# A change to a kernel

A Trainium2 kernel in Tile for eight cores. Each change is traced through the code before it is run; then its result is given, and at the end why.

## The inputs

From the reference program:

~~~python
D_MODEL = 1024
BATCH = 1
SEQ = 512
DEPTH = 1
DEC_BATCH = 1
DEC_SEQ = 1024
PAST_LEN = 128
HEAD_DIM = 64
H_A = 8
KV_A = 2
G_A = H_A // KV_A
H_B = 8
KV_B = 2
G_B = H_B // KV_B
D_A = H_A * HEAD_DIM
D_B = H_B * HEAD_DIM
D_MIX = D_A + D_B
IN_COLS = (H_A + 2 * KV_A + H_B + 2 * KV_B) * HEAD_DIM
WINDOW = 128
BLOCK = 128
KSPAN = BLOCK + 2 * WINDOW
NUM_BUCKETS = 32
MAX_DISTANCE = 128
GRID_W = 64
ROPE_THETA = 10000.0
AX_PAIRS = HEAD_DIM // 4
N_EXPERTS = 16
CAPACITY_FACTOR = 2
D_EXPERT = 512
D_PLE = 256
EPS = 1e-6
NEG = -1e30
kernel_name = "hymba_hybrid_encoder_ec_moe"
_drawn_inputs = setup_float32
def setup_float32(seed: int = 0) -> dict:
    key = jax.random.key(0)
    ks = jax.random.split(key, 24)
    f = jnp.float32
    def nrm(k, shape, scale):
        return jax.random.normal(k, shape, f) * scale
    def gain(k, shape):
        return 1.0 + 0.02 * jax.random.normal(k, shape, f)
    return {
        "x_prompt": nrm(ks[0], (BATCH, SEQ, D_MODEL), 1.0),
        "x_sample": nrm(ks[1], (DEC_BATCH, DEC_SEQ, D_MODEL), 1.0),
        "p_prompt": nrm(ks[2], (DEPTH, BATCH, SEQ, D_PLE), 1.0),
        "p_sample": nrm(ks[3], (DEPTH, DEC_BATCH, DEC_SEQ, D_PLE), 1.0),
        "g_attn": gain(ks[4], (DEPTH, D_MODEL)),
        "w_in": nrm(ks[5], (DEPTH, D_MODEL, IN_COLS), D_MODEL ** -0.5),
        "sink_a": nrm(ks[6], (DEPTH, H_A), 0.5),
        "rel_bias": nrm(ks[7], (NUM_BUCKETS, H_A), 0.5),
        "gq_b": gain(ks[8], (DEPTH, HEAD_DIM)),
        "gk_b": gain(ks[9], (DEPTH, HEAD_DIM)),
        "g_out_a": gain(ks[10], (DEPTH, D_A)),
        "g_out_b": gain(ks[11], (DEPTH, D_B)),
        "w_out": nrm(ks[12], (DEPTH, D_MIX, D_MODEL), D_MIX ** -0.5),
        "g_ffn": gain(ks[13], (DEPTH, D_MODEL)),
        "w_router": nrm(ks[14], (DEPTH, D_MODEL, N_EXPERTS), D_MODEL ** -0.5),
        "w_gate": nrm(ks[15], (DEPTH, N_EXPERTS, D_MODEL, D_EXPERT), D_MODEL ** -0.5),
        "w_up": nrm(ks[16], (DEPTH, N_EXPERTS, D_MODEL, D_EXPERT), D_MODEL ** -0.5),
        "w_down": nrm(ks[17], (DEPTH, N_EXPERTS, D_EXPERT, D_MODEL), D_EXPERT ** -0.5),
        "g_ple": gain(ks[18], (DEPTH, D_MODEL)),
        "w_ple_gate": nrm(ks[19], (DEPTH, D_MODEL, D_MODEL), D_MODEL ** -0.5),
        "w_ple_proj": nrm(ks[20], (DEPTH, D_PLE, D_MODEL), D_PLE ** -0.5),
        "g_final": gain(ks[21], (D_MODEL,)),
    }
def setup_float32(seed=0):
    import zlib
    import numpy as np
    out = dict(_drawn_inputs(seed))
    spreads = {}
    factors = {'sink_a': 8.0,
     'gq_b': 4.538,
     'gk_b': 4.208,
     'g_out_a': 4.457,
     'g_out_b': 4.335,
     'g_ffn': 4.518,
     'g_ple': 8.0,
     'g_final': 2.746}
    for name, (base, spread) in spreads.items():
        noise = np.random.default_rng([zlib.crc32(name.encode()), seed]).standard_normal(out[name].shape)
        drawn = base * np.exp(spread * noise) if base else spread * noise
        out[name] = __import__('jax').numpy.asarray(drawn.astype(out[name].dtype))
    for name, factor in factors.items():
        out[name] = (out[name] * factor).astype(out[name].dtype)
    return out
def setup_inputs():
    return {k: jnp.asarray(v).astype(jnp.bfloat16) for k, v in setup_float32(0).items()}
~~~

## The kernel

This version passes the check below. Parts that the changes do not touch are left out, as marked.

~~~python
import numpy as np
from contextlib import ExitStack
import concourse.bass as bass
from concourse import mybir
from concourse.libnrt import PhysicalAddress
from concourse.masks import make_identity
from concourse.replica_groups import get_dma_mask_from_physical, logical_to_physical_core_id
BF = mybir.dt.bfloat16
F16 = mybir.dt.float16
F32 = mybir.dt.float32
OP = mybir.AluOpType
AF = mybir.ActivationFunctionType
AX = mybir.AxisListType
NEG = -1e30
G8 = [list(range(8))]
EPS = 1e-6
def input_shard_spec():
    m = ("core_a", "core_b", "hbm")
    return {
        "x_prompt": (None, m, None),
        "x_sample": (None, m, None),
        "p_prompt": (None, None, m, None),
        "p_sample": (None, None, m, None),
        "w_gate": (None, m, None, None),
        "w_up": (None, m, None, None),
        "w_down": (None, m, None, None),
    }
def _t5_bucket(rel):
    n = np.abs(rel)
    ret = np.where(rel > 0, 16, 0)
    nf = np.maximum(n, 1).astype(np.float32)
    large = 8 + (np.log(nf / np.float32(8)) / np.float32(np.log(16.0)) * np.float32(8)).astype(np.int32)
    large = np.minimum(large, 15)
    return ret + np.where(n < 8, n, large)
# ... lines 35 to 59 left out
def kernel(tc, ins, outs):
    nc = tc.nc
    V, S, PE, GP, SY = nc.vector, nc.scalar, nc.tensor, nc.gpsimd, nc.sync
# ... lines 63 to 68 left out
    FD = nc.dram_tensor("f_dram", [8, 512], BF)
    pid_s = SY.partition_id()
    pid_g = GP.partition_id()
    with ExitStack() as st:
# ... lines 73 to 76 left out
        def C(shape, dt, name, pool=None):
            return (pool or cp).tile(shape, dt, name=name)
        ring, turn = ["pqpqp"], [0]
        def pm(dt=F32, k=None):
            if k is None:
                k = ring[0][turn[0] % len(ring[0])]
                turn[0] += 1
            if k == "a":
                return pacc(dt)
            return {"p": pmp, "q": pmq}[k].tile([128, 512] if dt == F32 else [128, 1024], dt, name="pm" + k)
        def pacc(dt=F32):
            return pap.tile([128, 512] if dt == F32 else [128, 1024], dt, name="pacc")
        class Exchange:
            def __init__(self, outs, n):
                self.cm = tc.collective(replica_groups=G8, shared_outs=outs, sems=n)
                with tc.high_priority():
                    self.cc = self.cm.__enter__()
                self.n, self.i = n, 0
            def send(self, pairs, kind="repeat"):
                sem, tot = self.cc.sems[self.i], 0
                with tc.high_priority():
                    for o, i, pat in pairs:
                        tot += self.cc.remote_dma_broadcast_einops(o, i, remote_sem=sem, **{kind: pat})
                    self.cc.wait_inc(sem, tot, acquire=[o for o, _, _ in pairs])
                self.i += 1
                if self.i == self.n:
                    self.cm.__exit__(None, None, None)
# ... lines 104 to 113 left out
        S.dma_start(out=gr[0:8, :], in_=ins["g_attn"][0].rearrange("(c p) -> c p", p=128))
# ... lines 115 to 143 left out
        V.tensor_tensor(out=pairm[:, 0, :], in0=id32[:, 0:64], in1=id32[:, 64:128], op=OP.add)
        V.tensor_copy(out=pairm[:, 1, :], in_=pairm[:, 0, :])
# ... lines 146 to 153 left out
        def rms_r(dst, ss, n, np_=128, late=False, over=1.0):
            w = ss.shape[-1]
            V.tensor_scalar(out=dst, in0=ss, scalar1=over**2 / n, scalar2=EPS * over**2, op0=OP.mult, op1=OP.add)
            i_ = GP.tensor_tensor(out=dst, in0=dst, in1=mhalf[0:np_, 0:w], op=OP.pow)
            if late:
                tc.keep_in_program_order(i_)
# ... lines 160 to 184 left out
        KB = C([128, 2, 8, 128], F16, "KB", sa)
        KHB = C([128, 2, 8, 128], F16, "KHB", sa)
        KBP = C([128, 2, 8, 64], F16, "KBP", at)
        KHBP = C([128, 2, 8, 64], F16, "KHBP", at)
        VBS = C([128, 8, 2, 130], F16, "VBS", sa)
        KA = C([128, 12, 2, 192], F16, "KA", sa)
        VAS = C([128, 10, 2, 130], F16, "VAS", sa)
        VP = C([128, 12, 2, 130], F16, "VP", at)
# ... lines 193 to 196 left out
        BT = C([128, 8, 384], BF, "BT", at)
# ... lines 198 to 205 left out
        pw = stB.enter_context(tc.sbuf_pool(name="qkvw", bufs=2))
        pg = pm(BF)
        PE.transpose(pg[:, 0:8], gr[0:8, :], idb[0:8, 0:8])
        V.tensor_copy(out=gT[:, 0:8], in_=pg[:, 0:8])
# ... lines 210 to 213 left out
        for hf in range(2):
# ... lines 215 to 218 left out
            xg = pw.tile([128, 512], F32, name="t1")[:].rearrange("p (c n) -> p c n", c=4)
# ... lines 220 to 226 left out
        xg = pw.tile([128, 512], F32, name="t1")[:].rearrange("p (c f n) -> p c f n", c=4, f=2)
        V.tensor_tensor(out=xg[:], in0=pt[:, 0:512].rearrange("p (c f n) -> p c f n", c=4, f=2),
                        in1=gT[:, 0:8].rearrange("p (f c) -> p c f", f=2).unsqueeze(3).to_broadcast([128, 4, 2, 64]), op=OP.mult)
        S.copy(xph[:], xg[:])
        V.tensor_tensor(out=xpl[:], in0=xg[:], in1=xph[:], op=OP.subtract)
# ... lines 232 to 240 left out
        def projS(a, b):
            pS = pm()
            for off, a0 in ((0, a), (256, b)) if b != a + 256 else ((0, a),):
                n = 512 if b == a + 256 else 256
                for c in range(8):
                    PE.matmul(pS[:, off : off + n], xh[:, c, :], win[:, c, a0 : a0 + n], start=(c == 0), stop=False)
                    PE.matmul(pS[:, off : off + n], xl[:, c, :], win[:, c, a0 : a0 + n], start=False, stop=(c == 7))
            vS = pa.tile([128, 512], F32, name="vS%d" % a)
            S.activation(vS[:], pS[:], AF.Copy, scale=rS[:, 0:1])
            return vS
        def projP(a, b):
            pP = pm()
            for c in range(8):
                for i, src in enumerate((xph, xpl)):
                    for j, a0 in enumerate((a, b)):
                        PE.matmul(pP[j * 64 : j * 64 + 64, 0:256], src[:, c % 4, c // 4, :], win[:, c, a0 : a0 + 256],
                                  start=(c == 0 and i == 0), stop=(c == 7 and i == 1))
            vP = pa.tile([128, 256], F32, name="vP%d" % a)
            S.activation(vP[:], pP[:, 0:256], AF.Copy, scale=rP[:, 0:1])
            return vP
        def normrope(val, p0, p1, H, i, nm, extra, dst):
            CT, ST = rope[nm]
# ... lines 263 to 266 left out
            sq = pw.tile([128, 512], F32, name="sq")[p0:p1, 0:w]
            S.activation(sq, val, AF.Square)
            ms = pw.tile([128, 8], F32, name="ms")[p0:p1, 0:H]
# ... lines 270 to 272 left out
            t1 = pw.tile([128, 512], F32, name="t1")[p0:p1, 0:w]
            t2 = pw.tile([128, 512], F32, name="t2")[p0:p1, 0:w]
# ... lines 275 to 284 left out
        for nm, cs in (("S", csS), ("P", csP)):
            CT = C([128, 2, 64], F32, "CT" + nm, pa)
            ST = C([128, 2, 2, 32], F32, "ST" + nm, pa)
# ... lines 288 to 303 left out
        KS_ = {k: C([128, 2, 192], F16, "KS" + k, pa) for k in "AB"}
        VS_ = C([128, 2, 2, 130], F16, "VSs", pa)
        VP_ = C([128, 2, 130], F16, "VPs", pa)
        kcP = pa.tile([128, 2, 128], F16, name="kcP")
        for k, p0 in (("B", 0), ("A", 64)):
            o = 0 if k == "B" else 256
            if k == "B":
                krS = pw.tile([128, 128], F32, name="krS")
                normrope(kvS[:, 0:128], 0, 128, 2, 1, "S", 1.0, krS[:])
                krP = pw.tile([128, 128], F32, name="krP")
                normrope(kvP[0:64, 0:128], 0, 64, 2, 1, "P", 1.0, krP[0:64, :])
                kvs, kvp = krS[:], krP[0:64, :]
            else:
                for src, vd in ((kvS[:].rearrange("p (k w g d) -> p k w g d", k=2, w=2, d=64)[:, :, 1], VS_[:]),
                                (kvP[:].rearrange("p (w g d) -> p w g d", w=2, d=64)[:, 1], VP_[:])):
                    one, hi, lo = (vd[:, :, :, 128:130], vd[:, :, :, 64:128], vd[:, :, :, 0:64]) if len(vd.shape) == 4 else (vd[:, :, 128:130], vd[:, :, 64:128], vd[:, :, 0:64])
                    GP.memset(one, 1.0)
                    GP.tensor_copy(out=hi, in_=src)
                    GP.tensor_tensor(out=lo, in0=src, in1=hi, op=OP.subtract)
# ... lines 323 to 325 left out
            kc = pw.tile([128, 2, 128], F16, name="kc")
# ... lines 327 to 343 left out
        def head_of(u, t):
            return 4 * (u // 2) + (u % 2) + 2 * t
        mres = {}
        hold = [False]
        def fixed(i_):
            if hold[0]:
                tc.keep_in_program_order(i_)
        def maxpass(k, nm):
            smp = nm == "S"
            q2s = (Q2s if smp else Q2p)[k]
            nk = (1024 if smp else 512) if k == "B" else (384 if smp else 320)
            ng = 8 if smp else 4
            pool = sm if smp else pc
            mx = sm.tile([128, 8, 2], F32, name="mx" + k + nm)
            nm16 = sm.tile([128, 8], F16, name="nm16" + k + nm)
            q2 = sm.tile([128, 8, 128], F16, name="q2" + k) if smp else pc.tile([128, 2, 4, 64], F16, name="q2P" + k)
            esk = None if k == "B" else pool.tile([128, 8], F32, name="esk" + nm)
            mres[k + nm] = (q2, esk)
            for u in range(ng):
# ... lines 363 to 384 left out
                if u % 4 == 3:
                    us = slice(u - 3, u + 1)
                    if k == "B" and smp:
                        V.tensor_tensor(out=mx[:, us, 0], in0=mx[:, us, 0], in1=mx[:, us, 1], op=OP.max)
                    if k == "A":
# ... lines 390 to 406 left out
                    if k == "A":
                        dsk = sm.tile([128, 8], F32, name="dsk" + nm)
                        V.tensor_tensor(out=dsk[:, us], in0=(sink8 if smp else sinkP)[:, us], in1=nm16[:, us], op=OP.add)
                        S.activation(esk[:, us], dsk[:, us], AF.Exp)
                yield
        J = C([128, 128], BF, "J", at)
        GP.memset(J[:], 0.0)
        GP.affine_select(out=J[:], in_=J[:], compare_op=OP.not_equal, fill=1.0, base=-127, pattern=[[1, 128]], channel_multiplier=1)
        JA = C([128, 2, 128], BF, "JA", at)
        GP.memset(JA[:], 0.0)
        GP.tensor_copy(out=JA[:, 0, 0:64], in_=J[:, 0:64])
        GP.tensor_copy(out=JA[:, 1, 64:128], in_=J[:, 0:64])
# ... lines 419 to 421 left out
        sb = C([128, 8], BF, "sb", pa)
        SY.dma_start(out=sb[:], in_=ins["sink_a"][0:1, :].to_broadcast([128, 8]))
        GP.tensor_copy(out=sink8[:], in_=sb[:])
        sv = sb[:].rearrange("p (v t b) -> p v t b", t=2, b=2)
        for t in range(2):
            GP.tensor_copy(out=sinkP[t * 64 : t * 64 + 64, :].rearrange("p (v b) -> p v b", b=2), in_=sv[t * 64 : t * 64 + 64, :, t, :])
        def qgroup(k):
            if k == "A":
                qS = projS(0, 256)
                yield
                qP = projP(0, 256)
                yield
            else:
                qS, qP = qB
            for nm, val, H, q2 in (("S", qS, 8, Q2s[k]), ("P", qP, 4, Q2p[k])):
                w = H * 64
                qr = pw.tile([128, 512], F32, name="sq")[:, 0:w]
# ... lines 439 to 443 left out
                q1s = pw.tile([128, 8, 128], F16, name="q1s")[:, 0:H]
# ... lines 445 to 452 left out
                else:
                    pv = pq[:, 0:512].rearrange("p (t b g n) -> p t b g n", t=2, b=2, g=2)
                    for g in range(2):
                        S.copy(Q1P[k][:, g].rearrange("p (b t) n -> p t b n", b=2), pv[:, :, :, g, :])
                yield
        for _ in qgroup("B"):
            pass
        GP.tensor_copy(out=KHB[0:64], in_=KB[0:64])
        GP.tensor_copy(out=KHBP[0:64], in_=KBP[0:64])
# ... lines 462 to 465 left out
        def mainpass(k, nm):
            q2, esk = mres[k + nm]
            smp = nm == "S"
            ng = 8 if smp else 4
            accs = [pacc() for _ in range(3 if smp else 2)]
            if k == "B":
                nkt = 8 if smp else 4
                kl = [128] * nkt
            else:
                nkt = 3
                kl = [128, 128, 128 if smp else 64]
            seen = [False] * len(accs)
            late = []
            for gs in ((0,), (1,)) if smp else ((0, 1),):
                for t in range(nkt):
# ... lines 481 to 483 left out
                    vts = []
                    for gi, g in enumerate(gs):
                        if k == "B":
                            if smp:
# ... lines 488 to 503 left out
                        if k == "A":
                            nq = 128 if smp else 64
                            if not smp or t != 1:
                                PE.matmul(so, mrow[:, 0 if smp else 1, t * 128 : t * 128 + n], E0[:, 0:w], start=False, stop=False, skip_group_check=True)
                            for i in range(4):
# ... lines 509 to 511 left out
                    cnt[0] += 1
                    if k == "B" and smp:
                        e32, eh, el = esets[i_ % 4]
                    else:
                        e32 = pe.tile([128, 512], F32, name="e32")
                        eh = pe.tile([128, 512], F16, name="eh")
                        el = pe.tile([128, 512], F16, name="el")
# ... lines 519 to 524 left out
                    i_ = (GP if on_g else V).tensor_tensor(out=el[0:n, :], in0=e32[0:n, :], in1=eh[0:n, :], op=OP.subtract)
                    if on_g and pin[0]:
                        tc.keep_in_program_order(i_)
                        pin[0] -= 1
                    def av(gs=gs, t=t, n=n, eh=eh, el=el, vts=vts):
                        for i in range(4):
# ... lines 531 to 535 left out
                            c0 = (u % 3) * 130
                            first = not seen[u // 3]
                            seen[u // 3] = True
                            m_ = PE.matmul(a[:, c0 : c0 + 129], eh[0:n, i * 128 : (i + 1) * 128], vt[:, 0:129], start=first, stop=False, skip_group_check=True)
# ... lines 540 to 542 left out
                    late.append(av)
                    if len(late) > (2 if k == "B" and smp else 1):
                        late.pop(0)()
                    yield
            for av in late:
                av()
            b0 = 0 if k == "A" else 1
            op_ = oS[:, b0 * 512 : b0 * 512 + 512].rearrange("p (h d) -> p h d", d=64) if smp else oP[:, b0 * 256 : b0 * 256 + 256].rearrange("p (h d) -> p h d", d=64)
            for b in range(len(accs)):
                u0 = 3 * b
                nu = min(3, ng - u0)
                a3 = accs[b][:, 0 : 130 * nu].rearrange("p (u d) -> p u d", d=130)
                la = pe.tile([128, 3, 64], F32, name="la")
                S.copy(la[:, 0:nu], a3[:, :, 0:64])
                den = pe.tile([128, 4], F32, name="den")
                if esk is not None:
                    V.tensor_tensor(out=den[:, 0:nu], in0=a3[:, :, 128], in1=esk[:, u0 : u0 + nu], op=OP.add)
                    V.reciprocal(den[:, 0:nu], den[:, 0:nu])
                else:
                    V.reciprocal(den[:, 0:nu], a3[:, :, 128])
                V.tensor_tensor(out=la[:, 0:nu], in0=a3[:, :, 64:128], in1=la[:, 0:nu], op=OP.add)
                V.tensor_tensor(out=op_[:, u0 : u0 + nu, :], in0=la[:, 0:nu], in1=den[:, 0:nu].unsqueeze(2).to_broadcast([128, nu, 64]), op=OP.mult)
        sc = stR.enter_context(tc.sbuf_pool(name="at2S", bufs=1, side="right"))
        KWS = C([128, 2, 384], F16, "KWS", sc)
        KHWS = C([128, 2, 384], F16, "KHWS", sc)
        VWS = C([128, 3, 2, 130], F16, "VWS", sc)
        i_ = GP.memset(KHWS[64:128], 0.0)
        tc.keep_in_program_order(i_)
        GP.memset(KHWS[64:65], 1.0)
        SY.dma_start(out=mrow[:].rearrange("p a n -> p (a n)"), in_=m_t[bass.ds(pid_s, 1), :, :].rearrange("o a n -> o (a n)").to_broadcast([128, 768]))
        i_ = GP.tensor_copy(out=KWS[:].rearrange("p g (s n) -> p g s n", s=3), in_=KA[:, bass.ds(pid_g + 1, 3), :, 0:128].rearrange("p s g n -> p g s n"))
        GP.tensor_copy(out=KHWS[0:64], in_=KWS[0:64])
        GP.tensor_copy(out=wo[0:1, 0, 0:1], in_=KWS[0:1, 0, 0:1])
# ... lines 576 to 580 left out
        for _ in range(2):
            next(qA)
        for _ in range(4):
# ... lines 584 to 596 left out
        for _ in mBS:
            pass
        for _ in qA:
# ... lines 600 to 602 left out
        V.tensor_copy(out=gT[:, 8:16], in_=pg[:, 8:16])
        stB.close()
        go = C([128, 1024], BF, "go")
        goP = C([128, 2, 2, 128], BF, "goP")
        gfb = C([128, 1024], BF, "gfb")
        gfP = C([128, 512], BF, "gfP")
        for i, nme in enumerate(("g_out_a", "g_out_b")):
            SY.dma_start(out=go[:, i * 512 : i * 512 + 512], in_=ins[nme][0:1, :].to_broadcast([128, 512]))
            gv = ins[nme][0:1, :].rearrange("o (v t n) -> o t v n", v=2, t=2)
            for t in range(2):
                SY.dma_start(out=goP[t * 64 : t * 64 + 64, i], in_=gv[:, t].to_broadcast([64, 2, 128]))
        SY.dma_start(out=gfb[:], in_=ins["g_ffn"][0:1, :].to_broadcast([128, 1024]))
        for f in range(2):
            SY.dma_start(out=gfP[f * 64 : f * 64 + 64, :], in_=ins["g_ffn"][0:1, f * 512 : f * 512 + 512].to_broadcast([64, 512]))
        mh = C([128, 1024], F16, "mh")
        ml = C([128, 1024], F16, "ml")
        mph = C([128, 512], F16, "mph")
        mpl = C([128, 512], F16, "mpl")
        hbS = C([128, 1024], BF, "hbS")
        hbP = C([128, 512], BF, "hbP")
        pkT = C([48, 192], BF, "pkT")
        sel = C([48, 2], BF, "sel")
        SY.dma_start(out=sel[:], in_=sel_t[bass.ds(pid_s, 1)].rearrange("o p e -> p (o e)"))
        selB = C([48, 2, 128], BF, "selB")
        U = C([128, 128], BF, "U")
        UL = C([128, 128], BF, "UL")
        cst = C([128, 4], BF, "cst")
        one, hp, hm = cst[:, 0:1], cst[:, 1:2], cst[:, 2:3]
        dup = C([128, 2, 2, 64], F16, "dup")
        io = C([128, 128], F16, "io")
        def split_t(src, hi, lo, n=4):
            pt = pm()
            for c in range(n):
                i_ = PE.transpose(pt[:, c * 128 : (c + 1) * 128], src[:, c * 128 : (c + 1) * 128], id32[:])
                if behind[0]:
                    tc.keep_in_program_order(i_)
                    behind[0] = False
            S.copy(hi, pt[:, 0 : n * 128])
            V.tensor_tensor(out=lo, in0=pt[:, 0 : n * 128], in1=hi, op=OP.subtract)
        xdone = {"S": xs, "P": xp}
        def post(k, nm):
            i = 0 if k == "A" else 1
            if nm == "S":
                sl = slice(i * 512, i * 512 + 512)
                og = pog.tile([128, 512], F32, name="og")
                V.tensor_tensor(out=og[:], in0=oS[:, sl], in1=go[:, sl], op=OP.mult)
                yield
                split_t(og[:], mh[:, sl], ml[:, sl])
                r = rowr(oS[:, sl], [(0, 512)], 512, "roS" + k, False)
                yield
                for f in range(2):
                    fs = slice(f * 512, (f + 1) * 512)
                    pS = pm()
                    for c in range(4 * i, 4 * i + 4):
                        i_ = PE.matmul(pS[:], mh[:, c * 128 : c * 128 + 128], wo[:, c, fs], start=(c == 4 * i), stop=False)
                        if k == "A" and f == 1 and c == 4 * i:
                            tc.keep_in_program_order(i_)
                        PE.matmul(pS[:], ml[:, c * 128 : c * 128 + 128], wo[:, c, fs], start=False, stop=(c == 4 * i + 3))
                    V.scalar_tensor_tensor(out=x1S[:, fs], in0=pS[:], scalar=r[:, 0:1], in1=xdone["S"][:, fs], op0=OP.mult, op1=OP.add)
                    yield
                xdone["S"] = x1S
            else:
                sl = slice(i * 256, i * 256 + 256)
                og = pog.tile([128, 512], F32, name="og")
                V.tensor_tensor(out=og[:, 0:256], in0=oP[:, sl], in1=goP[:, i].rearrange("p v n -> p (v n)"), op=OP.mult)
                yield
                split_t(og[:, 0:256], mph[:, sl], mpl[:, sl], 2)
                r = rowr(oP[:, sl], [(0, 256)], 512, "roP" + k, True)
                yield
                pP = pm()
                for c in range(4 * i, 4 * i + 4):
                    for j, src in enumerate((mph, mpl)):
                        for f in range(2):
                            PE.matmul(pP[f * 64 : f * 64 + 64, :], src[:, c * 64 : c * 64 + 64], wo[:, c, f * 512 : f * 512 + 512],
                                      start=(c == 4 * i and j == 0), stop=(c == 4 * i + 3 and j == 1))
                V.scalar_tensor_tensor(out=x1P[:], in0=pP[:], scalar=r[:, 0:1], in1=xdone["P"][:], op0=OP.mult, op1=OP.add)
                xdone["P"] = x1P
        def route(nm, pool):
            n = 128 if nm == "S" else 64
            if nm == "S":
                xg = oS
                r1 = rowr(x1S[:], [(0, 512), (512, 1024)], 1024, "r1S", False, True)
                for f in range(2):
                    fs = slice(f * 512, (f + 1) * 512)
                    V.tensor_tensor(out=xg[:, fs], in0=x1S[:, fs], in1=gfb[:, fs], op=OP.mult)
                    split_t(xg[:, fs], mh[:, fs], ml[:, fs])
                    yield
            else:
                xg = oP
                r1 = rowr(x1P[:], [(0, 512)], 1024, "r1P", True)
                V.tensor_tensor(out=xg[:], in0=x1P[:], in1=gfP[:], op=OP.mult)
                split_t(xg[:], mph[:], mpl[:])
                yield
            pr = pm()
            for c in range(8):
                for i in range(2):
                    if nm == "S":
                        lhs = (mh, ml)[i][:, c * 128 : c * 128 + 128]
                    else:
                        o = (c % 4) * 128 + (c // 4) * 64
                        lhs = (mph, mpl)[i][:, o : o + 64]
                    PE.matmul(pr[0:n, 0:16], lhs, wr[:, c, :], start=(c == 0 and i == 0), stop=(c == 7 and i == 1))
            yield
            lg = pool.tile([128, 16], F32, name="rlg" + nm)
            V.tensor_scalar(out=lg[0:n, :], in0=pr[0:n, 0:16], scalar1=r1[0:n, 0:1], scalar2=None, op0=OP.mult)
            mx = pool.tile([128, 1], F32, name="rmx" + nm)
            V.reduce_max(mx[0:n, :], lg[0:n, :], axis=AX.X, negate=True)
            ex = pool.tile([128, 16], F32, name="rex" + nm)
            sx = pool.tile([128, 1], F32, name="rsx" + nm)
            S.activation(ex[0:n, :], lg[0:n, :], AF.Exp, bias=mx[0:n, 0:1], accum_out=sx[0:n, :])
            V.reciprocal(sx[0:n, :], sx[0:n, :])
            aff = pool.tile([128, 16], F32, name="aff" + nm)
            V.tensor_scalar(out=aff[0:n, :], in0=ex[0:n, :], scalar1=sx[0:n, 0:1], scalar2=None, op0=OP.mult)
            pk = pool.tile([128, 3, 16], BF, name="pk" + nm)
            V.tensor_copy(out=pk[0:n, 0, :], in_=aff[0:n, :])
            V.tensor_tensor(out=aff[0:n, :], in0=aff[0:n, :], in1=pk[0:n, 0, :], op=OP.subtract)
            V.tensor_copy(out=pk[0:n, 1, :], in_=aff[0:n, :])
            V.tensor_tensor(out=pk[0:n, 2, :], in0=aff[0:n, :], in1=pk[0:n, 1, :], op=OP.subtract)
            c0 = 0 if nm == "S" else 128
            pkp = pm(BF)
            PE.transpose(pkp[0:48, 0:n], pk[0:n].rearrange("p a b -> p (a b)"), idb[0:n, 0:n])
            V.tensor_copy(out=pkT[:, c0 : c0 + n], in_=pkp[0:48, 0:n])
            S.activation((hbS if nm == "S" else hbP)[:], xg[:], AF.Copy, scale=r1[:, 0:1])
        stC = st.enter_context(ExitStack())
        pc = stC.enter_context(tc.sbuf_pool(name="at2", bufs=1))
        pe = stC.enter_context(tc.sbuf_pool(name="ew", bufs=3))
        pog = stC.enter_context(tc.sbuf_pool(name="og", bufs=1))
        KWP = C([128, 2, 320], F16, "KWP", pc)
        KHWP = C([128, 2, 320], F16, "KHWP", pc)
        VWP = C([128, 3, 2, 130], F16, "VWP", pc)
        VB2 = C([128, 4, 2, 130], F16, "VB2", pc)
        VWt = C([128, 6, 2, 130], F16, "VWt", pc)
        def tablesP():
            GP.memset(KHWP[64:128], 0.0)
            GP.memset(KHWP[64:65], 1.0)
            GP.tensor_copy(out=KWP[:].rearrange("p g (s n) -> p g s n", s=5), in_=KA[:, bass.ds(pid_g, 5), :, 128:192].rearrange("p s g n -> p g s n"))
            GP.tensor_copy(out=KHWP[0:64], in_=KWP[0:64])
            GP.memset(VWt[64:128, 5], 0.0)
            GP.tensor_copy(out=VWt[64:128, 0:5], in_=VP[64:128, bass.ds(pid_g, 5)])
            vw6 = VWt[64:128].rearrange("p (s t) g n -> p s t (g n)", t=2)
            vb8 = VP[0:64, 2:10].rearrange("p (s t) g n -> p s t (g n)", t=2)
            for t in range(2):
                SY.dma_start(out=VB2[t * 64 : t * 64 + 64].rearrange("p s g n -> p s (g n)"), in_=vb8[:, :, t, :])
                SY.dma_start(out=VWP[t * 64 : t * 64 + 64].rearrange("p s g n -> p s (g n)"), in_=vw6[:, :, t, :])
        def drain(*gens):
            for g in gens:
                for _ in g:
                    pass
        def mix(a, b, na=1, nb=1):
            a, b = iter(a), iter(b)
            la = lb = True
            while la or lb:
                for _ in range(na):
                    la = la and next(a, 0) is None
                for _ in range(nb):
                    lb = lb and next(b, 0) is None
        def chain(*fs):
            for f in fs:
                yield from f()
        def urgent(g):
            while True:
                old, ring[0] = ring[0], "q"
                with tc.high_priority():
                    r = next(g, 0)
                ring[0] = old
                if r is not None:
                    return
                yield
        ring[0] = "p"
        mAS = maxpass("A", "S")
        for _ in range(8):
            ring[0] = "q"
            next(mAS, 0)
            ring[0] = "p"
            next(nBS, 0)
        ring[0] = "q"
        drain(mAS)
        ring[0] = "p"
        drain(nBS)
        ring[0] = "pqpqp"
        hold[0] = False
        for e in range(2):
            SY.dma_start(out=wg[:, e], in_=ins["w_gate"][0, e].rearrange("(c p) n -> p c n", p=128))
            SY.dma_start(out=wu[:, e], in_=ins["w_up"][0, e].rearrange("(c p) n -> p c n", p=128))
        GP.tensor_copy(out=selB[:], in_=sel[:].unsqueeze(2).to_broadcast([48, 2, 128]))
        GP.memset(U[:], 1.0)
        GP.affine_select(out=U[:], in_=U[:], compare_op=OP.is_gt, fill=0.0, base=0, pattern=[[1, 128]], channel_multiplier=-1)
        GP.tensor_scalar(out=UL[:], in0=U[:], scalar1=2.0, scalar2=-1.0, op0=OP.mult, op1=OP.add)
        for i, v in enumerate((1.0, 0.5, -0.5)):
            GP.memset(cst[:, i : i + 1], v)
        GP.tensor_copy(out=dup[:], in_=idh[:].rearrange("p (h n) -> p h n", h=2).unsqueeze(2).to_broadcast([128, 2, 2, 64]))
        GP.iota(io[:], [[1, 128]], base=0, channel_multiplier=0, allow_small_or_imprecise_dtypes=True)
        tablesP()
        mix(mainpass("A", "S"), chain(lambda: maxpass("B", "P"), lambda: maxpass("A", "P"), lambda: post("B", "S")), 1, 2)
        stR.close()
        mo = st.enter_context(tc.sbuf_pool(name="moe", bufs=1, side="right"))
        stD = st.enter_context(ExitStack())
        pd = stD.enter_context(tc.sbuf_pool(name="ph3", bufs=1, side="right"))
        pw = stD.enter_context(tc.sbuf_pool(name="ph3w", bufs=2, side="right"))
        ATS = C([48, 8, 128], BF, "ATS", mo)
        ATP = C([48, 8, 64], BF, "ATP", mo)
        hS = C([128, 8, 1024], BF, "hS", mo)
        hP = C([128, 8, 512], BF, "hP", mo)
        SlS = C([128, 8, 2, 128], F16, "SlS", mo)
        SlP = C([128, 8, 2, 64], BF, "SlP", mo)
        xTS = C([128, 8, 2, 128], BF, "xTS", mo)
        GtS = C([128, 8, 2, 128], BF, "GtS", mo)
        gtS = C([128, 2], F32, "gtS", mo)
        gtP = C([128, 1], F32, "gtP", mo)
        ring[0] = "p"
        mix(urgent(chain(lambda: post("A", "S"), lambda: route("S", pd))), chain(lambda: mainpass("B", "P"), lambda: mainpass("A", "P")), 1, 1)
        xs_ = Exchange([ATS[:], hS[:]], 2)
        xs_.send([(ATS[:], pkT[:, 0:128], "R p f -> S p R f")])
        xs_.send([(hS[:], hbS[:], "R p f -> S p R f")])
        my = C([128, 24], F32, "my", pd)
        rk16 = C([128, 2, 24], F16, "rk16", pd)
        rbS = C([128, 2, 1024], F32, "rbS", pd)
        rbP = C([128, 2, 512], F32, "rbP", pd)
        def columns(nm):
            pmy = pm()
            n, c0 = (8, 0) if nm == "S" else (4, 16)
            for t in range(n):
                lhs = ATS[:, t, :] if nm == "S" else ATP[:, 2 * t : 2 * t + 2, :]
                PE.matmul(pmy[:, 2 * t : 2 * t + 2], lhs, sel[:], start=(t == 0), stop=(t == n - 1), skip_group_check=True)
            V.tensor_copy(out=my[:, c0 : c0 + 2 * n], in_=pmy[:, 0 : 2 * n])
            V.tensor_copy(out=rk16[:, 1, c0 : c0 + 2 * n], in_=my[:, c0 : c0 + 2 * n])
            for e in range(2):
                for f in range(2 if nm == "S" else 1):
                    pb = pm()
                    PE.matmul(pb[:], selB[:, e, :], ATS[:, 4 * f : 4 * f + 4, :] if nm == "S" else ATP[:], start=True, stop=True)
                    (S.copy if e == 0 else V.tensor_copy)((rbS if nm == "S" else rbP)[:, e, f * 512 : (f + 1) * 512], pb[:])
        prk = [pacc(), None]
        NACT = {0: 6, 1: 4}
        state = [True, True]
        def count(col, lhs, rhs):
            i, col = (1, col - 16) if col >= 16 else (0, col)
            PE.matmul(prk[i][:, col : col + 1], lhs, rhs, start=state[i], stop=False, skip_group_check=True)
            state[i] = False
        def direct(eng, row, col, N, nt, J, e, base):
            M = pw.tile([128, N], F16, name="M%d" % N)
            b = (J + 1) * 128
            eng.tensor_scalar(out=M[:, 0:b], in0=row[:, 0:b], scalar1=col, scalar2=None, op0=OP.is_lt)
            if b < N:
                eng.tensor_scalar(out=M[:, b:N], in0=row[:, b:N], scalar1=col, scalar2=None, op0=OP.is_le)
            Z = pw.tile([128, 128], F16, name="Z%d" % N)
            if eng is V:
                V.scalar_tensor_tensor(out=Z[:], in0=row[:, b - 128 : b], scalar=col, in1=U[:], op0=OP.is_equal, op1=OP.mult)
            else:
                eng.tensor_scalar(out=Z[:], in0=row[:, b - 128 : b], scalar1=col, scalar2=None, op0=OP.is_equal)
                eng.tensor_tensor(out=Z[:], in0=Z[:], in1=U[:], op=OP.mult)
            for I in range(nt):
                count(base + 2 * I + e, M[:, I * 128 : I * 128 + 128], one)
            count(base + 2 * J + e, Z[:], one)
        oh16 = oS[:].bitcast(F16)
        mas = [pd.tile([128, 1024], F16, name="Ma%d" % i)[:] for i in range(2)] + [oh16[:, 0:1024], oh16[:, 1024:2048]]
        zas = [pd.tile([128, 1024], F16, name="Za%d" % i)[:] for i in range(2)] + [mh[:], ml[:]]
        def rankS():
            columns("S")
            na = 0
            behind[0] = True
            jobs = [(J, e) for J in range(8) for e in (1, 0)]
            fast = [j for j in jobs if j[0] >= 8 - NACT[j[1]]]
            slow = [j for j in jobs if j not in fast]
            jobs = []
            while fast or slow:
                jobs += [fast.pop(0) for _ in range(min(2 if len(fast) > len(slow) else 1, len(fast)))]
                jobs += [slow.pop(0)] if slow else []
            for J, e in jobs:
                if True:
                    yield
                    if J >= 8 - NACT[e]:
                        M, Z = mas[na % 4], zas[na % 4]
                        na += 1
                        S.activation(M, rbS[:, e, :], AF.Sign, bias=my[:, 2 * J + e : 2 * J + e + 1], scale=-1.0)
                        V.tensor_scalar(out=Z, in0=M, scalar1=0.0, scalar2=None, op0=OP.is_equal)
                        Zd = pw.tile([128, 128], F16, name="Zd")
                        V.tensor_tensor(out=Zd[:], in0=Z[:, J * 128 : J * 128 + 128], in1=UL[:], op=OP.mult)
                        for I in range(8):
                            count(2 * I + e, M[:, I * 128 : I * 128 + 128], hp)
                            if I == J:
                                count(2 * I + e, Zd[:], hp)
                            else:
                                count(2 * I + e, Z[:, I * 128 : I * 128 + 128], hp if I > J else hm)
                    else:
                        direct(V, rbS[:, e, :], my[:, 2 * J + e : 2 * J + e + 1], 1024, 8, J, e, 0)
        mix(urgent(rankS()), chain(lambda: post("B", "P"), lambda: post("A", "P"), lambda: route("P", pd)), 1, 1)
        rkf = C([128, 16], F32, "rkf", pd)
        for e in range(2):
            V.tensor_scalar(out=rkf[:, e:16:2], in0=prk[0][:, e:16:2], scalar1=64.0 * NACT[e], scalar2=None, op0=OP.add)
        for q in range(16):
            (GP if q % 4 == 3 else V).tensor_scalar(out=SlS[:, q // 2, q % 2, :], in0=io[:], scalar1=rkf[:, q : q + 1], scalar2=None, op0=OP.is_equal)
        for c in range(8):
            p1 = pm(k="q")
            for t in range(8):
                PE.matmul(p1[:, 0:256], hS[:, t, c * 128 : c * 128 + 128], SlS[:, t].rearrange("p e n -> p (e n)"), start=(t == 0), stop=(t == 7))
            (S.copy if c % 2 else V.tensor_copy)(xTS[:, c, :, :], p1[:, 0:256].rearrange("p (e n) -> p e n", e=2))
        pgt = pacc()
        for t in range(8):
            for e in range(2):
                PE.matmul(pgt[:, e : e + 1], SlS[:, t, e, :], rk16[:, 1, 2 * t + e : 2 * t + e + 1], start=(t == 0 and e == 0), stop=(t == 7), skip_group_check=True)
        V.tensor_copy(out=gtS[:], in_=pgt[:, 0:2])
        for q in range(2):
            pt = pacc(F16)
            for i in range(8):
                PE.transpose(pt[:, i * 128 : (i + 1) * 128], SlS[:, (q * 8 + i) // 2, i % 2, :], idh[:])
            S.copy(GtS[:, q * 4 : q * 4 + 4].rearrange("p t e n -> p (t e n)"), pt[:])
        ring[0] = "p"
        xp_ = Exchange([ATP[:], hP[:]], 2)
        xp_.send([(ATP[:], pkT[:, 128:192], "R p f -> S p R f")])
        xp_.send([(hP[:], hbP[:], "R p f -> S p R f")])
        stC.close()
        stA.close()
        p4 = st.enter_context(tc.sbuf_pool(name="ph4", bufs=1))
# ... lines 916 to 927 left out
        SY.dma_start(out=psP[:], in_=ins["p_prompt"][0, 0])
        SY.dma_start(out=gfin[:], in_=ins["g_final"][:].unsqueeze(0).to_broadcast([128, 1024]))
        for f in range(2):
            SY.dma_start(out=gfinP[f * 64 : f * 64 + 64, :], in_=ins["g_final"][f * 512 : f * 512 + 512].unsqueeze(0).to_broadcast([64, 512]))
        p5 = st.enter_context(tc.sbuf_pool(name="ph5", bufs=1))
        p4w = st.enter_context(tc.sbuf_pool(name="ph4w", bufs=2))
        yS = C([128, 2, 1024], BF, "yS", p5)
        yP = C([128, 1024], BF, "yP", p5)
        def glu(pg_, pu_, dst, k):
            th = oP if k == "p" else p4w.tile([128, 512], F32, name="th")
            S.activation(th[:], pg_[:], AF.Tanh, scale=0.5)
            V.scalar_tensor_tensor(out=th[:], in0=th[:], scalar=1.0, in1=pg_[:], op0=OP.add, op1=OP.mult)
            ab = hbP if k == "p" else p4w.tile([128, 512], BF, name="ab")
            V.scalar_tensor_tensor(out=ab[:], in0=th[:], scalar=0.5, in1=pu_[:], op0=OP.mult, op1=OP.mult)
            pt = pm(BF, k)
            for c in range(4):
                PE.transpose(pt[:, c * 128 : (c + 1) * 128], ab[:, c * 128 : (c + 1) * 128], idb[:])
            S.copy(dst, pt[:, 0:512])
        acts = []
        for e in range(2):
# ... lines 948 to 953 left out
            aT = p5.tile([128, 512], BF, name="aT%d" % e)
# ... lines 955 to 957 left out
        columns("P")
        prk[1] = pm()
        for J in range(4):
            for e in range(2):
                direct(V, rbP[:, e, :], my[:, 16 + 2 * J + e : 17 + 2 * J + e], 512, 4, J, e, 16)
        V.tensor_copy(out=rk16[:, 0, 16:24], in_=prk[1][:, 0:8])
        pdup = pm()
        for h in range(2):
            PE.matmul(pdup[:, h * 16 : h * 16 + 16], dup[:, h].rearrange("p a n -> p (a n)"), rk16[:, :, 16:24], start=(h == 0), stop=(h == 1), skip_group_check=True)
        rk2 = C([128, 2, 2, 8], F16, "rk2", mo)
        V.tensor_copy(out=rk2[:].rearrange("p a b c -> p (a b c)"), in_=pdup[:, 0:32])
        for h in range(2):
            V.tensor_tensor(out=SlP[:].rearrange("p (t h) e n -> p t h e n", h=2)[:, :, h],
                            in0=io[:, 0:64].unsqueeze(1).unsqueeze(1).to_broadcast([128, 4, 2, 64]),
                            in1=rk2[:, h, 0, :].rearrange("p (t e) -> p t e", e=2).unsqueeze(3).to_broadcast([128, 4, 2, 64]), op=OP.is_equal)
        stD.close()
        p6 = st.enter_context(tc.sbuf_pool(name="ph6", bufs=1, side="right"))
        for f in range(2):
            fs = slice(f * 512, (f + 1) * 512)
            for e in range(2):
                py = pm(k="q")
                for c in range(4):
                    PE.matmul(py[:], acts[e][:, c * 128 : c * 128 + 128], wd[:, e, c, fs], start=(c == 0), stop=(c == 3))
                S.activation(yS[:, e, fs], py[:], AF.Copy, scale=gtS[:, e : e + 1])
        sdP = wgu[:, 1, 0]
        sdS = hS[:].rearrange("p r (f n) -> p r f n", f=2).rearrange("p r f n -> p (r f n)").rearrange("p (f r n) -> p f r n", f=2, r=8)
        rcS = p6.tile([128, 2, 8, 512], BF, name="rcS")
# ... lines 985 to 1006 left out
        V.tensor_copy(out=gtP[0:64, :], in_=pgt[0:64, 0:1])
        V.tensor_copy(out=gtP[64:128, :], in_=pgt[64:128, 1:2])
# ... lines 1009 to 1021 left out
        GP.tensor_copy(out=x1Ph, in_=x1P[:])
        GP.tensor_tensor(out=x1Pl, in0=x1P[:], in1=x1Ph, op=OP.subtract)
        xb = p4w.tile([128, 1024], BF, name="xb")
        xbT = p5.tile([128, 8, 128], BF, name="xbT")
        def sumS(f):
            fs = slice(f * 512, (f + 1) * 512)
            pz = pm(k="q")
            for r in range(8):
                PE.matmul(pz[:], idb[:], rcS[:, f, r, :], start=(r == 0), stop=(r == 7))
            V.tensor_tensor(out=x1S[:, fs], in0=pz[:], in1=x1S[:, fs], op=OP.add)
            S.copy(xb[:, fs], x1S[:, fs])
        def turnS(f):
            pt = pacc(BF)
            for c in range(4):
                cc = f * 4 + c
                PE.transpose(pt[:, c * 128 : (c + 1) * 128], xb[:, cc * 128 : (cc + 1) * 128], idb[:])
            V.tensor_tensor(out=xbT[:, 4 * f : 4 * f + 4, :], in0=pt[:, 0:512].rearrange("p (c n) -> p c n", c=4),
                            in1=gT[:, 8 + 4 * f : 12 + 4 * f].unsqueeze(2).to_broadcast([128, 4, 128]), op=OP.mult)
        ps = []
        for w_ in (wg, wu):
# ... lines 1042 to 1052 left out
        V.tensor_scalar(out=r2[:, 0:1], in0=r2[:, 0:1], scalar1=0.5, scalar2=None, op0=OP.mult)
        for f in range(2):
            fs = slice(f * 512, (f + 1) * 512)
            py = pm(k="p")
            for c in range(4):
                for e in range(2):
                    i_ = PE.matmul(py[e * 64 : e * 64 + 64, :], aTP[:, c * 128 + e * 64 : c * 128 + e * 64 + 64], wd[:, e, c, fs], start=(c == 0), stop=(c == 3))
                    if f == 0 and c == 0 and e == 0:
                        tc.keep_in_program_order(i_)
            V.tensor_scalar(out=yP[:, fs], in0=py[:], scalar1=gtP[:, 0:1], scalar2=None, op0=OP.mult)
# ... lines 1063 to 1071 left out
        for a_, b_ in cuts:
# ... lines 1073 to 1079 left out
            th = p4w.tile([128, 512], F32, name="th")
            S.activation(th[:, 0:n], pz[:, 0:n], AF.Tanh, scale=r2[:, 0:1])
            V.scalar_tensor_tensor(out=th[:, 0:n], in0=th[:, 0:n], scalar=1.0, in1=pq[:, 0:n], op0=OP.add, op1=OP.mult)
            V.scalar_tensor_tensor(out=x1S[:, fs], in0=th[:, 0:n], scalar=0.5, in1=x1S[:, fs], op0=OP.mult, op1=OP.add)
        pt = pacc()
        for c in range(4):
            cs_ = slice(c * 128, c * 128 + 128)
            for j, src in enumerate((x1Ph, x1Pl)):
                PE.matmul(pt[:, cs_], src[:, cs_], idb[:], start=(c == 0 and j == 0), stop=False, skip_group_check=True)
        for c in range(4):
            cs_ = slice(c * 128, c * 128 + 128)
# ... lines 1091 to 1096 left out
        xbP = p5.tile([128, 4, 2, 64], BF, name="xbP")
        V.tensor_tensor(out=xbP[:], in0=pt[:, 0:512].rearrange("p (c f n) -> p c f n", c=4, f=2),
                        in1=gT[:, 8:16].rearrange("p (f c) -> p c f", f=2).unsqueeze(3).to_broadcast([128, 4, 2, 64]), op=OP.mult)
        obS = xs
        for f in range(2):
            fs = slice(f * 512, (f + 1) * 512)
            i_ = V.scalar_tensor_tensor(out=obS[:, fs], in0=x1S[:, fs], scalar=r3[:, 0:1], in1=gfin[:, fs], op0=OP.mult, op1=OP.mult)
            tc.keep_in_program_order(i_)
        i_ = V.tensor_tensor(out=x1P[:], in0=pz[:], in1=x1P[:], op=OP.add)
        tc.keep_in_program_order(i_)
        cm = tc.collective(replica_groups=G8, shared_outs=[sdS[:, 0], sdS[:, 1], OPt], sems=3)
        with tc.high_priority():
            cc = cm.__enter__()
        def to_first(*sends):
            with tc.high_priority():
                for arm in tc.SwitchCoreId([mybir.EngineType.Pool], n=128):
# ... lines 1113 to 1119 left out
                    else:
                        if len(sends) == 2:
                            cc.wait_entry_barrier(synchronizes=[sdS[:, 0], sdS[:, 1], OPt])
                        for sem, o, _ in sends:
                            cc.wait_inc(sem, sum(bin(m).count("1") for m in mask[1:]), acquire=[o])
        to_first(*((cc.sems[f], sdS[:, f], obS[:, f * 512 : f * 512 + 512]) for f in range(2)))
        oS4 = outs[1][0].rearrange("(r p) (f d) -> f p r d", p=128, f=2)
# ... lines 1127 to 1129 left out
        ss = C([128, 3], F32, "ssP")
        S.activation(junk[:, 0:512], x1P[:], AF.Square, accum_out=ss[:, 0:1])
        halves = [(0, 256), (256, 512)]
        zs = []
# ... lines 1134 to 1149 left out
        th = p4w.tile([128, 512], F32, name="th")
        obP = xp
        for i, (a_, b_) in enumerate(halves):
            hs = slice(a_, b_)
            pz = zs[i]
            S.activation(th[:, hs], pz[:, 0:256], AF.Tanh, scale=r2[:, 0:1])
            V.scalar_tensor_tensor(out=th[:, hs], in0=th[:, hs], scalar=1.0, in1=pqP[:, hs], op0=OP.add, op1=OP.mult)
            V.scalar_tensor_tensor(out=x1P[:, hs], in0=th[:, hs], scalar=0.5, in1=x1P[:, hs], op0=OP.mult, op1=OP.add)
        for i, (a_, b_) in enumerate(halves):
            S.activation(junk[:, a_:b_], x1P[:, a_:b_], AF.Square, accum_out=ss[:, 1 + i : 2 + i])
        V.tensor_tensor(out=th[:], in0=x1P[:], in1=gfinP[:], op=OP.mult)
        pp = pacc()
# ... lines 1162 to 1165 left out
        V.tensor_scalar(out=obP[:, 0:256], in0=th[:, 0:256], scalar1=r3[:, 0:1], scalar2=None, op0=OP.mult)
        S.activation(obP[:, 256:512], th[:, 256:512], AF.Copy, scale=r3[:, 0:1])
        to_first((cc.sems[2], OPt, obP[:]))
        cm.__exit__(None, None, None)
# ... lines 1170 to 1175 left out
~~~

## The check

Each version is built for the chip and then run in the instruction-level simulator with its race detector on. The run must end, and the outputs must be finite and agree with the reference within bounds. A version can fail by a data race, a semaphore race, a deadlock, NaN or inf, wrong values, a read of memory that it has not written, or a refusal by the build. The simulator fills memory that was never written with NaN and refuses most reads of bytes that still belong to an earlier tile. Tile gives a tile its slot at its first write; tiles of one tag take their slots in the order in which the code first writes them, while other ready work may be reordered; a deadlock over slots is found when the kernel is built.

## Change 1, to the kernel above

~~~diff
--- before.py
+++ after.py
@@ -625,9 +625,8 @@
         SY.dma_start(out=sel[:], in_=sel_t[bass.ds(pid_s, 1)].rearrange("o p e -> p (o e)"))
         selB = C([48, 2, 128], BF, "selB")
         U = C([128, 128], BF, "U")
-        UL = C([128, 128], BF, "UL")
         cst = C([128, 4], BF, "cst")
-        one, hp, hm = cst[:, 0:1], cst[:, 1:2], cst[:, 2:3]
+        one, mone = cst[:, 0:1], cst[:, 1:2]
         dup = C([128, 2, 2, 64], F16, "dup")
         io = C([128, 128], F16, "io")
         def split_t(src, hi, lo, n=4):
@@ -787,8 +786,7 @@
         GP.tensor_copy(out=selB[:], in_=sel[:].unsqueeze(2).to_broadcast([48, 2, 128]))
         GP.memset(U[:], 1.0)
         GP.affine_select(out=U[:], in_=U[:], compare_op=OP.is_gt, fill=0.0, base=0, pattern=[[1, 128]], channel_multiplier=-1)
-        GP.tensor_scalar(out=UL[:], in0=U[:], scalar1=2.0, scalar2=-1.0, op0=OP.mult, op1=OP.add)
-        for i, v in enumerate((1.0, 0.5, -0.5)):
+        for i, v in enumerate((1.0, -1.0)):
             GP.memset(cst[:, i : i + 1], v)
         GP.tensor_copy(out=dup[:], in_=idh[:].rearrange("p (h n) -> p h n", h=2).unsqueeze(2).to_broadcast([128, 2, 2, 64]))
         GP.iota(io[:], [[1, 128]], base=0, channel_multiplier=0, allow_small_or_imprecise_dtypes=True)
@@ -832,7 +830,6 @@
                     PE.matmul(pb[:], selB[:, e, :], ATS[:, 4 * f : 4 * f + 4, :] if nm == "S" else ATP[:], start=True, stop=True)
                     (S.copy if e == 0 else V.tensor_copy)((rbS if nm == "S" else rbP)[:, e, f * 512 : (f + 1) * 512], pb[:])
         prk = [pacc(), None]
-        NACT = {0: 6, 1: 4}
         state = [True, True]
         def count(col, lhs, rhs):
             i, col = (1, col - 16) if col >= 16 else (0, col)
@@ -856,39 +853,48 @@
         oh16 = oS[:].bitcast(F16)
         mas = [pd.tile([128, 1024], F16, name="Ma%d" % i)[:] for i in range(2)] + [oh16[:, 0:1024], oh16[:, 1024:2048]]
         zas = [pd.tile([128, 1024], F16, name="Za%d" % i)[:] for i in range(2)] + [mh[:], ml[:]]
+        sgn = C([128, 16], F32, "sgn", pd)
+        krk = C([128, 16], F32, "krk", pd)
+        rsum = C([128, 16], F32, "rsum", pd)
+        GP.memset(sgn[:, 0:2], 1.0)
+        GP.memset(sgn[:, 2:16], -1.0)
+        GP.memset(krk[:, 0:2], 0.0)
+        for I in range(1, 8):
+            GP.memset(krk[:, 2 * I : 2 * I + 2], 128.0 * (9 - I))
         def rankS():
             columns("S")
-            na = 0
             behind[0] = True
-            jobs = [(J, e) for J in range(8) for e in (1, 0)]
-            fast = [j for j in jobs if j[0] >= 8 - NACT[j[1]]]
-            slow = [j for j in jobs if j not in fast]
-            jobs = []
-            while fast or slow:
-                jobs += [fast.pop(0) for _ in range(min(2 if len(fast) > len(slow) else 1, len(fast)))]
-                jobs += [slow.pop(0)] if slow else []
-            for J, e in jobs:
-                if True:
+            yield
+            for e in (1, 0):
+                H = mas[e]
+                S.activation(H, rbS[:, e, :], AF.Sign, bias=my[:, e : e + 1], scale=-1.0)
+                S.activation(H, H, AF.Relu, scale=-1.0, accum_out=rsum[:, e : e + 1])
+                T = zas[2 + e].rearrange("p (t n) -> p t n", t=8)
+                GP.tensor_tensor(out=T, in0=rbS[:, e, :].rearrange("p (t n) -> p t n", t=8),
+                                 in1=my[:, e:16:2].unsqueeze(2).to_broadcast([128, 8, 128]), op=OP.is_equal)
+                GP.tensor_tensor(out=T, in0=T, in1=U[:].unsqueeze(1).to_broadcast([128, 8, 128]), op=OP.mult)
+            vb = [mas[2], mas[3], zas[0], zas[1]]
+            nv = 0
+            for J in range(1, 8):
+                for e in (1, 0):
+                    q = 2 * J + e
+                    G = vb[nv % 4]
+                    nv += 1
+                    V.tensor_scalar(out=G[:, J * 128 : 1024], in0=rbS[:, e, J * 128 : 1024], scalar1=my[:, q : q + 1], scalar2=0.0,
+                                    op0=OP.is_le, op1=OP.add, accum_out=rsum[:, q : q + 1])
+                    for I in range(J + 1, 8):
+                        count(2 * I + e, G[:, I * 128 : I * 128 + 128], one)
+                    if J in (2, 4):
+                        H = mas[e] if J == 2 else zas[2 + e]
+                        for I in range(8 if J == 4 else 7):
+                            i0 = I if J == 4 else I + 1
+                            count(2 * i0 + e, H[:, i0 * 128 : i0 * 128 + 128], one if J == 4 else mone)
                     yield
-                    if J >= 8 - NACT[e]:
-                        M, Z = mas[na % 4], zas[na % 4]
-                        na += 1
-                        S.activation(M, rbS[:, e, :], AF.Sign, bias=my[:, 2 * J + e : 2 * J + e + 1], scale=-1.0)
-                        V.tensor_scalar(out=Z, in0=M, scalar1=0.0, scalar2=None, op0=OP.is_equal)
-                        Zd = pw.tile([128, 128], F16, name="Zd")
-                        V.tensor_tensor(out=Zd[:], in0=Z[:, J * 128 : J * 128 + 128], in1=UL[:], op=OP.mult)
-                        for I in range(8):
-                            count(2 * I + e, M[:, I * 128 : I * 128 + 128], hp)
-                            if I == J:
-                                count(2 * I + e, Zd[:], hp)
-                            else:
-                                count(2 * I + e, Z[:, I * 128 : I * 128 + 128], hp if I > J else hm)
-                    else:
-                        direct(V, rbS[:, e, :], my[:, 2 * J + e : 2 * J + e + 1], 1024, 8, J, e, 0)
         mix(urgent(rankS()), chain(lambda: post("B", "P"), lambda: post("A", "P"), lambda: route("P", pd)), 1, 1)
         rkf = C([128, 16], F32, "rkf", pd)
-        for e in range(2):
-            V.tensor_scalar(out=rkf[:, e:16:2], in0=prk[0][:, e:16:2], scalar1=64.0 * NACT[e], scalar2=None, op0=OP.add)
+        V.tensor_tensor(out=rsum[:], in0=rsum[:], in1=sgn[:], op=OP.mult)
+        V.tensor_tensor(out=rsum[:], in0=rsum[:], in1=krk[:], op=OP.add)
+        V.tensor_tensor(out=rkf[:], in0=prk[0][:, 0:16], in1=rsum[:], op=OP.add)
         for q in range(16):
             (GP if q % 4 == 3 else V).tensor_scalar(out=SlS[:, q // 2, q % 2, :], in0=io[:], scalar1=rkf[:, q : q + 1], scalar2=None, op0=OP.is_equal)
         for c in range(8):
~~~

### Trace

1. Hunks in order.
- Constants: `UL` goes. `hp, hm` become `mone = cst[:, 1:2]`.
- Fills: the `UL` build goes. `cst` columns 0 and 1 get 1.0 and -1.0; column 2 is no longer written.
- `NACT` goes.
- New `sgn`, `krk`, `rsum`, each [128,16] F32 in `pd`, with GP memsets for the first two.
- `rankS`: new. `mas[0:2]` hold the block-0 masks, `mh`/`ml` the tie masks T, and oS halves plus Za0/Za1 the masks G. Counts still go to `prk[0]`, columns 0 to 15.
- `rkf`: three V adds or multiplies in place of `64.0 * NACT[e]`.

2. The rank required. The rank of token i is the number of tokens with greater affinity, plus equal ones with a smaller index. The kept `direct` shows this: `is_lt` up to block J, `is_le` above it, and equality times U on the diagonal. `affine_select` keeps 1 where n - p > 0, so U[p,n]=1 for n>p.

3. Block 0, e=1. The first activation gives Sign(my[:,1] - row). The second, `AF.Relu, scale=-1.0`, gives H[j,i] = 1 exactly where a_i > a_j, and 0 on equality. `rsum[:, 1]` is the count of all 1024 tokens above j. For block 0 that is the whole rank apart from ties, matching sgn=1 and krk=0. Self gives 0. The operation is in place with equal access patterns on one engine.

4. J=1, e=1: q=3. G columns 128..1023 hold [a_i <= a_j], and `rsum[:, 3]` is their row sum over 7 blocks. Tokens above j in blocks 1..7 number 896 - rsum. Self satisfies `is_le`, so it is not counted as above. Block 0 adds sum over j0 of [a_i <= a_j0] = 128 - sum of H, so the constant is 1024. `krk` at I=1 is 128*(9-1)=1024. Agreement.

5. J=4: blocks 4..7 give 512 - rsum. Blocks 1..3 arrive through `count(2 * I + e, G[...], one)` for I=4 from J=1,2,3. Block 0 gives 128 - H. The constant is 640, and 128*(9-4)=640. At J=7, G is `[:, 896:1024]`, the inner range(8,8) is empty, and krk=256=128+128. The negative sign comes from `sgn[:, 2:16]` = -1.

6. Do the H and T counts visit every column with the right sign? At J=2, `range(7)` with i0=I+1 gives blocks 1..7, operand `mas[e]`, and `mone`. At J=4, `range(8)` gives blocks 0..7, operand `zas[2 + e]`, and `one`. The conditional sits inside the e loop, so both experts pass. T[j,t,n] is [row(t,n) == my(j,2t+e)]*U[j,n], contracted over j: equal tokens earlier in the same block. Across blocks, ties are resolved by `is_le` from an earlier block and by strict greater from a later one. The arithmetic is complete.

7. Does every column of `prk[0]` that is read get written? Columns 0 and 1 are written only by T at i0=0. Columns 2 and 3 get H and T, the others G too. `rkf` reads `prk[0][:, 0:16]`, all covered. The first `count` (J=1, e=1, column 5) carries start=True. The Trainium skill's PSUM page says this clears the bank's has_written bits and that later writes without the flag overwrite where the bit is clear, so columns first touched later start correctly.

8. Could H's counts run ahead of that start? They follow it in code on the same PSUM tile, and Tile keeps two TensorE instructions on one bank in queue order. The same PSUM page says matmuls complete in program order. The clear therefore comes first.

9. Buffers. vb = [oS low, oS high, Za0, Za1]; H uses Ma0 and Ma1; T uses `mh` (e=0) and `ml` (e=1). No two roles share bytes. `mh`/`ml` were read by route S's matmuls, and oS by the `hbS` activation, all traced earlier, so the overwrites get WAR waits. post and route for P use `mph`, `mpl` and oP, not these. G's first two J values use four different buffers; J=3 reuses oS halves whose PE reads from J=1 were traced earlier. The reads of G start at (J+1)*128, inside the columns just written, so leftovers below J*128 are never read.

10. Are all `rsum` columns written before the product? 0 and 1 by ScalarE, 2 to 15 by VectorE through q=2J+e. `sgn` and `krk` are filled over 0:2 and 2:16, with krk in pairs for I=1..7. All precede the first read, and Tile orders the engines. `my` columns 0..15 and `rbS` come from `columns("S")`. `cst[:, 2]` loses its last printed reader with `hm`.

11. Dropped names: `UL`, `hp`, `hm` and `NACT` have no remaining printed use; `direct` still uses `one` and U. Tags M1024, Z1024 and Zd disappear from `pw`, while M512 and Z512 remain for P. Space: three 64-byte tiles are added and several KiB removed; no shortage.

12. Legality. GpSimd operands `rbS`, `my`, `mh` and U are all in SBUF. The broadcast `[128, 8, 128]` from `my[:, e:16:2]` has the needed shape, 1:16:2 giving eight entries. T's second operation reads, per partition, what the same core wrote, so no cross-core hazard exists. VectorE's `is_le` leaves 0/1 in F16, which is exact, and accumulates into F32. Whether add serves as the accumulation operator is not printed; a sum is the reading that fits. ScalarE's accumulator goes to F32 as at `accum_out=sx`. The final add takes one PSUM input and one SBUF input.

13. Pins. `behind[0] = True` still precedes the first yield; the P-side `split_t` transpose is then pinned after the J=1, e=1 counts. Those wait for V and the ATS exchange, neither of which needs post B P. The late `pow` on GP may sit behind the four T operations; these need `columns`, U and free `mh`/`ml`, all earlier. The second exchange follows the first on every core. No cycle appears. The body of `rowr` is left out and not needed for this.

14. Precision: `rsum` and counts are at most 1024, exact in F32, and H, G, T are 0 or 1. Self equality of row and column was already relied on by strict `is_lt`, so `is_le` needs nothing more.

15. Forecast: no fault was found. The riskiest new access is the G mask with its fused `accum_out=rsum[:, q : q + 1]`, whose value is closed by `128.0 * (9 - I)`; remaining doubt lies in builder acceptance of that form and of GpSimd `is_equal`. The version is expected to pass.

Verdict before the run: it passes the check (chance of passing: 84 in 100).

### Result

The version was refused by the build.

~~~text
AssertionError: tensor_tensor on nc.gpsimd: is_equal with in0 dt.float32, in1 dt.float32 and out dt.float16 has no Pool-engine datapath: with a floating-point out the Pool engine runs only pow, or add, subtract and mult on floating-point inputs (neuron-cc: NCC_IBIR766 "the Pool engine only supports pow/add/subtract/mult for float TensorTensor", or NCC_IXCG966 / NCC_IXCG083 when in0 is a 32- or 64-bit integer); use nc.vector.tensor_tensor
~~~

## Trying a fix

The message refuses `is_equal` as a tensor_tensor on nc.gpsimd with `in0` float32, `in1` float32 and `out` float16. In the new `rankS` loop those are `rbS[:, e, :]`, the broadcast of `my[:, e:16:2]` and `T`, a view of `mh` or `ml`, both F16. With a floating-point output, Pool's tensor_tensor offers only pow, or add, subtract and mult on floating-point inputs, so the first line that builds `T` set this off; step 12 checked only placement and shape. The second `T` line is a mult of F16 by BF and is within the list. A repair must make the same 0/1 equality mask on an engine with that comparison. VectorE has it: the `SlP` lines run it with a broadcast operand. Eight Pool `tensor_scalar` calls per expert would be a longer patch. No other printed Pool tensor_tensor compares.

~~~diff
--- before.py
+++ after.py
@@ -871,6 +871,6 @@
                 S.activation(H, H, AF.Relu, scale=-1.0, accum_out=rsum[:, e : e + 1])
                 T = zas[2 + e].rearrange("p (t n) -> p t n", t=8)
-                GP.tensor_tensor(out=T, in0=rbS[:, e, :].rearrange("p (t n) -> p t n", t=8),
-                                 in1=my[:, e:16:2].unsqueeze(2).to_broadcast([128, 8, 128]), op=OP.is_equal)
+                V.tensor_tensor(out=T, in0=rbS[:, e, :].rearrange("p (t n) -> p t n", t=8),
+                                in1=my[:, e:16:2].unsqueeze(2).to_broadcast([128, 8, 128]), op=OP.is_equal)
                 GP.tensor_tensor(out=T, in0=T, in1=U[:].unsqueeze(1).to_broadcast([128, 8, 128]), op=OP.mult)
             vb = [mas[2], mas[3], zas[0], zas[1]]
~~~

VectorE writes the same 1024 mask values per expert, and Pool's mult by `U` then waits for them through Tile. No slot, byte range or PSUM column changes, and the operands of the comparison are ready after `columns`. The refused form is gone. What may have been hidden behind it is a second refusal or wrong sum from `op1=OP.add` with `accum_out` on VectorE; the rank arithmetic itself closes, so passing is likely. Chance of passing: 83 in 100.

The patched version passed the check.

The run confirms that `is_equal` on VectorE builds, and that the mask, the fused `accum_out` and the rank sums then pass together; the patched version was not run on a chip. The patch cures the fault and adds no order beyond what the data need. It gives up Pool's share of the comparison: two more `tensor_tensor` calls fall to VectorE, while both multiplies stay on Pool. No other printed place needs mending.

## Why change 1 failed

An elementwise op is legal only for an engine, an instruction form and dtypes taken together. For Pool's `tensor_tensor` the rule comes from the message itself. Before the change nothing printed broke it: `rankS` made its equality masks on VectorE, by a `tensor_scalar` on the sign mask or by `direct(V, ...)`.

On a chip. The build refuses this version, so no program exists and nothing reaches a chip.

The trace in hindsight. Step 12 went wrong. It passed the call by memory and shape ("all in SBUF", "eight entries") and never tested the op against the engine and dtypes. Step 15 then left "GpSimd `is_equal`" as a remaining doubt but still forecast a pass.

The exact list of ops is printed only in the message, but the code gave a warning. Among the printed lines of the starting kernel, the `tensor_tensor` calls that name `GP` use only pow and subtract; `is_equal` on Pool appears only as `tensor_scalar`, as in `(GP if q % 4 == 3 else V).tensor_scalar(out=SlS[...], ... op0=OP.is_equal)`. `direct` makes the same split in its branch for an engine other than VectorE, though every printed call passes V: it uses `eng.tensor_scalar` for the compare and `eng.tensor_tensor` for the mult. The tensor-tensor compare for `SlP` is on V.

The rank arithmetic of steps 3 to 6 is kept by the patched version: 128*(9-1)=1024 at J=1 and 256 at J=7. The fused `accum_out`, in the access that step 15 called riskiest, also stands there unchanged.

To carry over. When a change puts an elementwise op on GpSimd, check the op together with the instruction form and the dtypes of inputs and output: per the message, a Pool `tensor_tensor` with floating-point output takes only pow, or add, subtract and mult on floating-point inputs. The patched version does the equality compare as a VectorE `tensor_tensor`.
